# A change to a kernel

A Trainium2 kernel in Tile. Each change is traced through the code before it is run; then its result is given, and at the end why.

## The inputs

From the reference program:

~~~python
D_MODEL = 2048
BATCH = 1
SEQ = 256
DEPTH = 2
N_MIXERS = 2
N_CONV_LAYERS = (DEPTH + 1) // 2
N_DN_LAYERS = DEPTH // 2
CONV_KERNEL = 31
DN_HEAD_K = 128
DN_HEAD_V = 128
DN_NUM_K_HEADS = D_MODEL // DN_HEAD_K
DN_NUM_V_HEADS = 2 * DN_NUM_K_HEADS
DN_KEY_DIM = DN_NUM_K_HEADS * DN_HEAD_K
DN_VALUE_DIM = DN_NUM_V_HEADS * DN_HEAD_V
DN_QKV_DIM = 2 * DN_KEY_DIM + DN_VALUE_DIM
DN_IN_DIM = DN_QKV_DIM + DN_VALUE_DIM + 4 * DN_NUM_V_HEADS
DN_SHORT_CONV = 5
CHUNK = 64
FFN_HIDDEN = ((8 * D_MODEL // 3 + 255) // 256) * 256
RMS_EPS = 1e-6
LN_EPS = 1e-5
kernel_name = "hybrid_conformer_gdn_encoder"
~~~

The reference program's inputs, by name, type and shape:

~~~text
x: float32 [1, 256, 2048]
mix_norm: float32 [2, 2048]
ffn_norm: float32 [2, 2048]
final_norm: float32 [2048]
cv_w_pw1: float32 [1, 2048, 4096]
cv_b_pw1: float32 [1, 4096]
cv_w_dw: float32 [1, 31, 2048]
cv_b_dw: float32 [1, 2048]
cv_ln_g: float32 [1, 2048]
cv_ln_b: float32 [1, 2048]
cv_w_pw2: float32 [1, 2048, 2048]
cv_b_pw2: float32 [1, 2048]
dn_w_in: float32 [1, 2048, 12416]
dn_w_conv: float32 [1, 5, 8192]
dn_a_log: float32 [1, 2, 32]
dn_dt_bias: float32 [1, 2, 32]
dn_norm_w: float32 [1, 128]
dn_w_out: float32 [1, 4096, 2048]
ffn_w_gate_up: float32 [2, 2048, 11264]
ffn_w_down: float32 [2, 5632, 2048]
~~~

## The kernel

This version passes the check below. Parts that the changes do not touch are left out, as marked.

~~~python
from contextlib import ExitStack, nullcontext
import concourse.bass as bass
import concourse.tile as tile
from concourse import mybir
from concourse._compat import with_exitstack
F32 = mybir.dt.float32
F32R = mybir.dt.float32r
AF = mybir.ActivationFunctionType
ALU = mybir.AluOpType
AX = mybir.AxisListType
P = 128
S = 256
D = 2048
KD = D // P
FFN = 5632
KF = FFN // P
NKH = 16
NVH = 32
TAPS = 31
CK = 8
CS = 4
NEG = -1.0e30
PSB = {"lin": 3, "sum": 1, "a": 1, "b": 2, "g": 1}
HP = 550
OUT0 = 26
LAST = 2500
ORDER = "q0 zzz q1 zzzzzzzz q2 v0 q3 zzz v1 q4 v2 q5 zzz v3 q6 v4 q7 zzz v5 v6 zzzz v7 zzzzzzzz".split()
LAG = 6
STEP = 3
CHAIN = 1200
FIRST = 4
SHIFTED = 6
NPE = [5] * 12 + [6, 6, 6, 13]
NPOOL = [11] * 12 + [11, 11, 11, 4]
NDIAG = 16
WP = 800
RAW = 3
HI = 4
XB = 6
FIRSTS = 4
PRE = 4
MORE = 2
PAR = {}
_n = 0
for _name, _w in (
    ("mixn", 2 * KD), ("ffnn", 2 * KD), ("finn", KD), ("bpw1", 2 * KD),
    ("bdw", KD), ("lng", KD), ("lnb", KD), ("bpw2", KD), ("wcv", 64 * 5), ("nw", 1),
    ("alog", 1), ("dtb", 1), ("wdw", KD * TAPS),
):
    PAR[_name] = _n
    _n += _w
NPAR = _n
CST = {}
NRES = PAR["wdw"]
_n = 0
for _name, _w in (
    ("ident", P), ("ones", P), ("le", P), ("ge", P), ("lt", P), ("gt", P), ("maskf", P), ("maskb", P),
    ("sel", 16), ("bmask", 4), ("fm", 1), ("bm", 1), ("sgn", 1), ("mhalf", 1),
    ("eps6", 1), ("eps5", 1),
# ... lines 60 to 62 left out
NCST = _n
def fv(ap, off, *dims):
    return bass.AP(ap.tensor, ap.offset + off, [list(ap.ap[0]), *[list(d) for d in dims]])
class Trunk:
    def __init__(self, ctx, tc, x, par, cst, pw1, pw2, win, wout, gu, dn, out):
# ... lines 68 to 70 left out
        nc = self.nc
        pool = lambda name, **kw: ctx.enter_context(tc.tile_pool(name=name, bufs=1, **kw))
        self.cp = pool("const")
        self.wp = pool("weights")
        self.sp = pool("small")
        self.xp = pool("acts")
        self.ps = pool("psum", space=bass.MemoryType.PSUM)
        self.uid = 0
        self.pending = None
        self.tasks = None
        self.ahead = self.more = None
        self.split_ahead = []
        self.turn = False
        self.parts, self.nsplit = None, 0
        self.cst = self.cp.tile([P, NCST], F32, name="cst_sb")
        self.par = self.cp.tile([P, NRES], F32, name="par_sb")
        self.dram = pool("scratch", space=bass.MemoryType.DRAM)
        self.h_d = self.dram.tile([P, KD, S], F32, name="h_d")
    def new_h(self):
        self.hs = ExitStack()
        hp = self.hs.enter_context(self.tc.tile_pool(name=self.nm("resid"), bufs=1))
        self.h = [hp.tile([P, S], F32, tag=f"h{k}", name=self.nm(f"h{k}")) for k in range(KD)]
    def load_h(self, src, a=0, b=KD):
        for k in range(a, b):
            self.nc.sync.dma_start(self.h[k], src[:, k, :])
    def load_first(self, srcs):
        nc = self.nc
        raws = [self.raw_tile() for _ in range(2 * len(srcs))]
        part = lambda c, a, b: [
            nc.sync.dma_start(raws[c // CK * len(srcs) + i][:, (a + c % CK) * P : (b + c % CK) * P],
                              s[:, (c + a) * P : (c + b) * P]) for i, s in enumerate(srcs)]
        self.load_h(self.x, 0, 1)
        nc.scalar.dma_start(self.par, self.par_d[:, :NRES])
        part(0, 0, CS)
        self.load_h(self.x, 1, CS)
        part(CS, 0, CS)
        self.load_h(self.x, CS, CK)
        part(CK, 0, CK)
        self.load_h(self.x, CK, KD)
        nc.sync.dma_start(self.cst, self.cst_d)
        self.ahead = [raws[: len(srcs)], raws[len(srcs) :]]
    def free_h(self):
        self.hs.close()
    def nm(self, base):
        self.uid += 1
        return f"{base}_{self.uid}"
    def c(self, name, i=0, n=None):
        w = n if n is not None else 1
        return self.cst[:, CST[name] + i : CST[name] + i + w]
    def mat(self, name):
        return self.cst[:, CST[name] : CST[name] + P]
    def p(self, name, i=0):
        return self.par[:, PAR[name] + i : PAR[name] + i + 1]
    def raw_tile(self):
        self.turn = not self.turn
        pool = self.more if self.more is not None and self.turn else self.wp
        return pool.tile([P, CK * P], F32, tag="raw", bufs=RAW, name=self.nm("raw"))
    def raw_weights(self, src, k0, n):
        raw = self.raw_tile()
        self.raw_dma = self.nc.sync.dma_start(raw[:, : n * P], src[:, k0 * P : (k0 + n) * P])
        return raw
    def halves(self, raw, i, n, pool=None):
        nc = self.nc
        r = raw[:, i * P : (i + n) * P]
        self.nsplit += 1
        bufs = XB if pool else HI
        if self.parts is not None and self.nsplit % 3 == 0:
            pool, bufs = self.parts, MORE
        hi, lo = ((pool or self.wp).tile([P, CS * P], F32R, tag=t, bufs=bufs, name=self.nm(t))[:, : n * P] for t in ("hi", "lo"))
        with self.tc.high_priority(WP):
            nc.scalar.copy(hi, r)
            nc.vector.tensor_tensor(lo, r, hi.bitcast(F32), op=ALU.subtract)
        return [(hi[:, x * P : (x + 1) * P], lo[:, x * P : (x + 1) * P]) for x in range(n)]
    def products(self, srcs, kt, acts, wide=False, tags=("lin",), pool=None, order=None):
        nc = self.nc
        order = order or range(kt)
        accs = [self.ps.tile([P, 512], F32, tag=t, bufs=PSB[t], name=self.nm("acc")) for t in tags]
        for k0 in range(0, kt, CK):
            n = min(CK, kt - k0)
            raws = self.ahead.pop(0) if self.ahead else [self.raw_weights(s, k0, n) for s in srcs]
            for i in range(0, n, CS):
                m = min(CS, n - i)
                ws = [self.split_ahead.pop(0) if self.split_ahead else self.halves(r, i, m, pool) for r in raws]
                for x in range(k0 + i, k0 + i + m):
                    k = order[x]
                    a = acts[k]
                    first, last = x == 0, x == kt - 1
                    for acc, w in zip(accs, ws):
                        hi, lo = w[k - k0 - i]
                        if wide:
                            if not first:
                                nc.tensor.matmul(acc[:, S:], lo, a[:, :S], start=False, stop=False)
                            nc.tensor.matmul(acc, hi, a, start=first, stop=last)
                            if first:
                                nc.tensor.matmul(acc[:, S:], lo, a[:, :S], start=False, stop=False)
                        else:
                            nc.tensor.matmul(acc[:, :S], hi, a[:, :S], start=first, stop=False)
                            nc.tensor.matmul(acc[:, :S], hi, a[:, S:], start=False, stop=False)
                            nc.tensor.matmul(acc[:, :S], lo, a[:, :S], start=False, stop=last)
                if self.tasks is not None:
                    self.step()
        if self.pending is not None:
            with self.tc.high_priority(HP):
                self.rstd = self.pending()
            self.pending = None
        return [(acc[:, :S], acc[:, S:]) if wide else acc[:, :S] for acc in accs]
    def spawn(self, task):
        self.tasks.append([self.now, task])
    def step(self):
        self.now += 1
        for t in list(self.tasks):
            if t[0] <= self.now:
                with self.tc.high_priority(CHAIN):
                    n = next(t[1], None)
                if n is None:
                    self.tasks.remove(t)
                else:
                    t[0] = self.now + n
    def linear(self, src, kt, acts, wide=False):
        return self.products([src], kt, acts, wide)[0]
    def split(self, dst, src, eng=None):
        nc = self.nc
        nc.scalar.copy(dst[:, :S], src)
        (eng or nc.vector).tensor_tensor(dst[:, S:], src, dst[:, :S].bitcast(F32), op=ALU.subtract)
    def norm_begin(self):
        self.ss = self.sp.tile([P, S], F32, tag="ss", bufs=2, name=self.nm("ss"))
        self.ss_n = 0
        self.xs = [None] * KD
    def norm_tile(self, k, wname, wi, prep=True, first=None):
# ... lines 200 to 202 left out
        if prep:
            xs = self.xp.tile([P, 2 * S], F32R, tag=f"xs{k}", name=self.nm(f"xs{k}"))
# ... lines 205 to 212 left out
        if self.ss_n:
            sq = (first or self.sp).tile([P, S], F32, tag="m" if first else "sq", bufs=4 if first else 1, name=self.nm("sq"))
        last = not prep and k == KD - 1
# ... lines 216 to 218 left out
        else:
            (nc.vector if last else nc.gpsimd).tensor_tensor(sq, h, h, op=ALU.mult)
        self.rest = sq if last else None
        if last:
            self.warm(AF.Sqrt, self.ss)
        elif self.ss_n:
            (nc.vector if first else nc.gpsimd).tensor_tensor(self.ss, self.ss, sq, op=ALU.add)
        self.ss_n += 1
    def token_sum(self, *ts):
        acc = self.ps.tile([P, S], F32, tag="sum", bufs=PSB["sum"], name=self.nm("tsum"))
        for n, t in enumerate(ts):
            self.nc.tensor.matmul(acc, self.mat("ones"), t, start=(n == 0), stop=(n == len(ts) - 1))
        return acc
    def warm(self, func, after):
        t = self.sp.tile([P, 1], F32, tag="warm", bufs=1, name=self.nm("warm"))
        self.nc.scalar.activation(t, after[:, :1], func)
    def rsqrt(self, src, scale, eps, then=None, out=None):
        nc = self.nc
        r = self.sp.tile([P, S], F32, tag="rstd", bufs=2, name=self.nm("rstd"))
        nc.scalar.activation(r, src, AF.Sqrt, scale=scale, bias=eps)
        if then is not None:
            self.warm(then, r)
        out = r if out is None else out
        nc.vector.reciprocal(out, r)
        return out
    def norm_end(self):
        ss = [self.ss] if self.rest is None else [self.ss, self.rest]
        self.pending = lambda: self.rsqrt(self.token_sum(*ss), 1.0 / D, self.c("eps6"))
    def conv_module(self, next_norm):
        nc, tc, sp = self.nc, self.tc, self.sp
        self.new_h()
        self.load_first([self.pw1[0], self.pw1[KD]])
        with tc.tile_pool(name="conv", bufs=1, reuse_waits="tile") as cv:
            self.norm_begin()
            with tc.high_priority(HP):
                for k in range(KD):
                    self.norm_tile(k, "mixn", 0, first=cv)
            self.norm_end()
            xs = self.xs
            new = lambda tag, bufs: cv.tile([P, S], F32, tag=tag, bufs=bufs, name=self.nm(tag))
            half = TAPS // 2
            wdw = cv.tile([P, KD * TAPS], F32, name="wdw")
            nc.sync.dma_start(wdw, self.par_d[:, NRES:])
            ups = []
            for i in range(4):
                up = cv.tile([P, S + 2 * half], F32, name=f"up{i}")
                nc.gpsimd.memset(up[:, :half], 0.0)
                nc.gpsimd.memset(up[:, half + S :], 0.0)
                ups.append(up)
            us, ds = [], []
            shift = None
            sums = {}
            def add(key, t, n, last):
                if n == 0:
                    tag = "a" if key == "s1" else "sum"
                    sums[key] = self.ps.tile([P, S], F32, tag=tag, bufs=PSB[tag], name=self.nm(key))
                nc.tensor.matmul(sums[key], self.mat("ones"), t, start=(n == 0), stop=last)
            def second(j):
                d = us[j]
                if j < SHIFTED:
                    nc.gpsimd.tensor_tensor(d, d, shift, op=ALU.subtract)
                if j >= FIRST:
                    add("s1", d, j - FIRST, j == KD - 1)
                sq = new("lsq", 2)
                self.sq_done = nc.scalar.activation(sq, d, AF.Square)
                add("s2", sq, j, j == KD - 1)
                ds.append(d)
            for j in range(KD):
                if j == 0:
                    pa, pg = self.products([self.pw1[j], self.pw1[KD + j]], KD, xs, tags=("lin", "lin"))
                else:
                    pa = self.linear(self.pw1[j], KD, xs)
                rstd = self.rstd
                ta, tg = new("ta", 2), new("tg", 2)
                up = ups[j % 4]
                u = up[:, half : half + S]
# ... lines 295 to 297 left out
                with tc.high_priority(LAST if j == KD - 1 else 0):
                    nc.vector.tensor_tensor(tg, pg, rstd, op=ALU.mult)
                    nc.scalar.activation(tg, tg, AF.Sigmoid, bias=self.p("bpw1", KD + j))
                    nc.vector.scalar_tensor_tensor(u, ta, self.p("bpw1", j), tg, op0=ALU.add, op1=ALU.mult)
                    w = lambda t: wdw[:, j * TAPS + t : j * TAPS + t + 1]
                    x = lambda t: up[:, t : t + S]
                    acc = new(f"a{j}", 1)
                    npe, npool = NPE[j], NPOOL[j]
                    own = None
                    if j == KD - 1:
                        own = self.ps.tile([P, S], F32, tag="b", bufs=PSB["b"], name=self.nm("own"))
                    diags = []
                    for t in range(2, 2 + npe):
                        g = cv.tile([P, P], F32, tag="diag", bufs=NDIAG, name=self.nm("diag"))
                        nc.scalar.activation(g, self.mat("ident"), AF.Copy, scale=w(t))
                        diags.append(g)
                    r = [self.ps.tile([P, S], F32, tag=g, bufs=PSB[g], name=self.nm("r")) for g in ("b", "g")]
                    for n, g in enumerate(diags):
                        nc.tensor.matmul(r[0], g, x(2 + n), start=(n == 0), stop=(n == npe - 1))
                    if j < SHIFTED:
                        nc.scalar.activation(r[1], x(1), AF.Copy, scale=w(1))
                    else:
                        nc.vector.scalar_tensor_tensor(r[1], x(1), w(1), shift, op0=ALU.mult, op1=ALU.subtract)
                    nc.scalar.activation(acc, x(0), AF.Identity, scale=w(0), bias=self.p("bdw", j))
                    for t in range(2 + npe, 2 + npe + npool):
                        m = new("m", 4)
                        scaled = nc.scalar.activation(m, x(t), AF.Copy, scale=w(t))
                        nc.gpsimd.tensor_tensor(acc, acc, m, op=ALU.add)
                    rs = (own, r[1]) if own else r
                    for n, t in enumerate(range(2 + npe + npool, TAPS)):
                        o = rs[n % 2]
                        if n == 0 and own:
                            nc.vector.tensor_scalar(o, x(t), w(t), None, op0=ALU.mult)
                        else:
                            nc.vector.scalar_tensor_tensor(o, x(t), w(t), o, op0=ALU.mult, op1=ALU.add)
                    if own:
                        self.more = cv
                        with tc.issue_after(self.raw_dma.ins):
                            raws = [self.raw_weights(self.pw2[c], 0, CK) for c in range(FIRSTS)]
                        pre = [None] * FIRSTS
                        def highs(c):
                            r = raws[c][:, : CS * P]
                            hi, lo = (cv.tile([P, CS * P], F32R, tag=t, bufs=XB, name=self.nm(t)) for t in ("hi", "lo"))
                            nc.scalar.copy(hi, r)
                            pre[c] = (r, hi, lo)
                        def weights(c, after):
                            r, hi, lo = pre[c]
                            with tc.issue_after(after.ins):
                                nc.vector.tensor_tensor(lo, r, hi.bitcast(F32), op=ALU.subtract)
                            pre[c] = [(hi[:, x * P : (x + 1) * P], lo[:, x * P : (x + 1) * P]) for x in range(CS)]
                        with tc.issue_after(scaled.ins):
                            for c in range(PRE):
                                highs(c)
                    if own:
                        part = new("part", 1)
                        nc.vector.tensor_copy(part, own)
                        for o in (r[1], r[0]):
                            t = nc.vector.tensor_tensor(part, o, part, op=ALU.add)
                        weights(0, t)
                        t = nc.vector.tensor_tensor(acc, acc, part, op=ALU.add)
                        weights(1, t)
                        weights(2, t)
                    else:
                        for o in r:
                            nc.vector.tensor_tensor(acc, acc, o, op=ALU.add)
                us.append(acc)
                if j < FIRST:
                    add("s1", acc, j, j == FIRST - 1)
                if j == KD - 1:
                    self.warm(AF.Sqrt, tg)
                if j == FIRST - 1:
                    shift = new("shift", 1)
                    nc.scalar.activation(shift, sums["s1"], AF.Copy, scale=1.0 / (FIRST * P))
                    for i in range(FIRST):
                        second(i)
                elif j >= FIRST:
                    second(j)
            dm, dq, var = new("dm", 1), new("dq", 1), new("var", 1)
            lr, ml = (self.ps.tile([P, S], F32, tag="b", bufs=PSB["b"], name=self.nm("ln")) for _ in range(2))
            order = range(KD)
            ys = [cv.tile([P, 2 * S], F32R, tag=f"y{j}", name=self.nm("y")) for j in order]
            with tc.high_priority(HP), tc.manual_schedule(engines={mybir.EngineType.DVE, mybir.EngineType.Activation}):
                nc.vector.tensor_scalar(dm, sums["s1"], 1.0 / D, None, op0=ALU.mult)
                nc.scalar.activation(dq, sums["s1"], AF.Square, scale=1.0 / D)
                known = nc.vector.scalar_tensor_tensor(var, sums["s2"], 1.0 / D, dq, op0=ALU.mult, op1=ALU.subtract)
                rt = self.sp.tile([P, S], F32, tag="rstd", bufs=2, name=self.nm("rstd"))
                nc.scalar.activation(rt, var, AF.Sqrt, scale=1.0, bias=self.c("eps5"))
                self.warm(AF.Silu, rt)
                nc.vector.reciprocal(lr, rt)
                nc.vector.tensor_tensor(ml, dm, lr, op=ALU.mult)
                for n in range(KD + 4):
                    if n < KD:
                        nc.vector.tensor_tensor(ds[n], ds[n], lr, op=ALU.mult)
                    if 0 <= n - 1 < KD:
                        d = ds[n - 1]
                        ml_done = nc.vector.tensor_tensor(d, d, ml, op=ALU.subtract)
                        ml_done = ml_done if n < 5 else ml_kept
                        ml_kept = ml_done
                        nc.scalar.activation(d, d, AF.Silu, scale=self.p("lng", n - 1), bias=self.p("lnb", n - 1))
                    if 0 <= n - 2 < KD:
                        nc.scalar.copy(ys[n - 2][:, :S], ds[n - 2])
                    if 0 <= n - 4 < KD:
                        y = ys[n - 4]
                        nc.vector.tensor_tensor(y[:, S:], ds[n - 4], y[:, :S].bitcast(F32), op=ALU.subtract)
            self.norm_begin()
            weights(3, known)
            with tc.issue_after(ml_done.ins):
                self.ahead, self.split_ahead = [raws], pre[:PRE]
                first = self.products(self.pw2[:FIRSTS], KD, ys, wide=True, tags=("lin", "lin", "lin", "g", "a")[:FIRSTS], pool=cv, order=order)
            self.more = None
            self.turn = False
            for j in range(KD):
                a0, a1 = first[j] if j < FIRSTS else self.linear(self.pw2[j], KD, ys, wide=True)
                nc.vector.scalar_tensor_tensor(
                    self.h[j], a0, self.p("bpw2", j), self.h[j], op0=ALU.add, op1=ALU.add)
                nc.vector.tensor_tensor(self.h[j], a1, self.h[j], op=ALU.add)
                self.norm_tile(j, *next_norm)
            self.norm_end()
    def ffn(self, layer, next_norm, prep=True, store=False):
        nc, tc, sp = self.nc, self.tc, self.sp
        xs = self.xs
        with tc.tile_pool(name=f"ffn{layer}", bufs=1, reuse_waits="tile") as fp:
            hid = []
            for j in range(KF):
                self.more = fp if j > 1 else None
                new = lambda tag: fp.tile([P, S], F32, tag=tag, bufs=2, name=self.nm(tag))
                g0, g1 = self.linear(self.gu[layer, j], KD, xs, wide=True)
                rstd = self.rstd
                tg, tu, hf = new("tg"), new("tu"), new("hf")
                nc.scalar.copy(tg, g1)
                nc.vector.tensor_tensor(tg, g0, tg, op=ALU.add)
                nc.vector.tensor_tensor(tg, tg, rstd, op=ALU.mult)
                nc.scalar.activation(tg, tg, AF.Silu)
                nc.gpsimd.tensor_tensor(tg, tg, rstd, op=ALU.mult)
                u0, u1 = self.linear(self.gu[layer, KF + j], KD, xs, wide=True)
                nc.scalar.copy(tu, u1)
                nc.vector.tensor_tensor(tu, u0, tu, op=ALU.add)
                nc.vector.tensor_tensor(hf, tu, tg, op=ALU.mult)
                hs = fp.tile([P, 2 * S], F32R, tag=f"hs{j}", name=self.nm("hs"))
                self.split(hs, hf)
                hid.append(hs)
            self.norm_begin()
            for j in range(KD):
                for acc in self.linear(self.dn[layer, j], KF, hid, wide=True):
                    nc.vector.tensor_tensor(self.h[j], acc, self.h[j], op=ALU.add)
                if store:
                    nc.sync.dma_start(self.h_d[:, j, :], self.h[j])
                self.norm_tile(j, *next_norm, prep=prep)
            self.more = None
            self.norm_end()
    def deltanet(self, next_norm):
# ... lines 449 to 451 left out
        self.c_d = dram.tile([NVH, 2 * S], F32, name="c_d")
        self.a_d = [dram.tile([P, 1024], F32, name=f"a_d{v}") for v in range(NVH)]
        self.z_d = [dram.tile([P, S], F32, name=f"z_d{v}") for v in range(NVH)]
        self.y_d = [dram.tile([P, S], F32, name=f"y_d{v}") for v in range(NVH)]
        G = NKH // 2
        with (tc.tile_pool(name="dn0", bufs=1, reuse_waits="tile") as d0,
              tc.tile_pool(name="dn1", bufs=1, reuse_waits="tile") as d1):
# ... lines 459 to 462 left out
            self.v, self.gated, self.inv, self.rt, self.heads_done = {}, 0, {}, {}, [False] * G
            xd = {}
            for what in ORDER:
                n = int(what[1:]) if what[0] in "qv" else 0
                if what[0] == "q":
                    self.dn_qk(n, xd)
                elif what[0] == "v":
                    for i in range(4 * n, 4 * n + 4):
# ... lines 471 to 481 left out
        with (tc.tile_pool(name="out0", bufs=1, reuse_waits="tile") as o0,
              tc.tile_pool(name="out1", bufs=1, reuse_waits="tile") as o1):
            ys = []
            for v in range(NVH):
                y = o0.tile([P, S], F32, tag="y", bufs=4, name=self.nm("y"))
                nc.sync.dma_start(y, self.y_d[v])
                t = (o0 if v < OUT0 else o1).tile([P, 2 * S], F32R, tag=f"ys{v}", name=self.nm("ys"))
                self.split(t, y)
                ys.append(t)
            self.norm_begin()
            first = self.products(self.wout[:3], NVH, ys, wide=True, tags=("lin", "lin", "lin"))
            for j in range(KD):
                for acc in first[j] if j < 3 else self.linear(self.wout[j], NVH, ys, wide=True):
                    nc.vector.tensor_tensor(self.h[j], acc, self.h[j], op=ALU.add)
                self.norm_tile(j, *next_norm)
            self.norm_end()
    DN = {
        "t": (S, 2), "u": (S, 2), "th": (S, 2), "s2": (S, 3), "qk": (S, 4), "sq": (S, 2), "kk": (4 * P, 1), "kq": (4 * P, 1),
        "cb": (2 * S, 2), "e": (768, 2), "am": (1024, 2), "ar": (1024, 2), "zr": (S, 4), "xd": (16 * P, 2),
        "w0": (1024, 1), "pd": (1024, 1), "F": (256, 1), "pb": (16 * P, 2), "z32": (8 * P, 1), "z64": (8 * P, 1), "bl": (8 * 64, 1),
        "w1s": (S, 2), "w2s": (S, 2), "rx": (S, 2), "ot": (S, 4), "on": (S, 2), "v": (S, 6),
        "stk": (1024, 1), "tri": (1024, 1), "na": (1, 1), "nwh": (1, 1), "dg": (128, 1), "cr": (64, 1),
        "os": (8, 2), "rt": (24, 4), "rs": (S, 1),
    }
    EARLY = {"stk", "tri", "z32", "z64", "bl", "xd", "w0", "pd", "F", "cb", "e", "am", "kk", "kq", "qk", "rs", "sq"}
    def d(self, tag, rows=P):
        n, bufs = self.DN[tag]
        pool = self.d0 if tag in self.EARLY else self.d1
        return pool.tile([rows, n], F32, tag=tag, bufs=bufs, name=self.nm(tag))
    def pst(self, tag, rows=P):
        n, bufs = S if tag in ("b", "sum") else 4 * P, PSB[tag]
        return self.ps.tile([rows, n], F32, tag=tag, bufs=bufs, name=self.nm("ps" + tag))
    def dn_setup(self):
        nc = self.nc
        self.filled = False
        self.S, self.T = self.d("stk"), self.d("tri")
# ... lines 518 to 527 left out
    def dn_gates(self):
        nc = self.nc
        V = nc.vector
        acc = self.linear(self.win[96], KD, self.xs)
        y, e, r, s, m, q = self.d("t"), self.d("u"), self.d("th"), self.d("s2"), self.d("th"), self.d("s2")
        V.tensor_tensor(y, acc, self.rstd, op=ALU.mult)
        V.tensor_scalar(y, y, self.c("sgn"), self.p("dtb"), op0=ALU.mult, op1=ALU.add)
        V.scalar_tensor_tensor(e, y, -1.0, y, op0=ALU.mult, op1=ALU.max)
        nc.scalar.activation(e, e, AF.Exp, scale=-1.0)
        V.tensor_scalar(m, y, 0.0, None, op0=ALU.max)
        V.tensor_scalar(r, e, 2.0, None, op0=ALU.add)
# ... lines 539 to 548 left out
        for b in range(2):
            nc.tensor.transpose(tp[:, b * P : (b + 1) * P], m[:, b * P : (b + 1) * P], self.mat("ident"))
        gt = self.d("v")
        nc.scalar.copy(gt, tp)
        gt = gt.rearrange("p (b r) -> p b r", b=2)
        mats = (self.mat("le"), self.mat("ge"))
        ct = self.pst("b")
        for d in range(2):
# ... lines 557 to 579 left out
        acc = self.linear(self.win[n], KD, self.xs)
        t, u = self.d("t"), self.d("u")
        w = lambda i: self.p("wcv", n * 5 + i)
        nc.vector.tensor_tensor(t, acc, self.rstd, op=ALU.mult)
        nc.scalar.activation(u, t, AF.Copy, scale=w(2))
# ... lines 585 to 590 left out
    def silu2(self, u, tag):
        nc = self.nc
        th, s2 = self.d("th"), self.d(tag)
        nc.scalar.activation(th, u, AF.Tanh, scale=0.5)
        nc.vector.scalar_tensor_tensor(s2, th, 1.0, u, op0=ALU.add, op1=ALU.mult)
        return s2
    def dn_qk(self, g, xd):
        nc = self.nc
        act, sqs = [], []
        self.spawn(self.dn_norm(g, act, sqs, xd))
        for r in range(4):
            s2 = self.short_conv((r % 2) * NKH + 2 * g + r // 2)
            sq = self.d("sq")
            nc.scalar.activation(sq, s2, AF.Square)
            act.append(s2)
            sqs.append((self.now, sq))
    def dn_norm(self, g, act, sqs, xd):
        nc = self.nc
        ss = None
# ... lines 610 to 638 left out
    def dn_front(self, g, qk, xds):
        nc = self.nc
        xd = xds[g] = self.d("xd")
        for h in range(2):
# ... lines 643 to 655 left out
            for w in range(2):
# ... lines 657 to 679 left out
                nc.sync.dma_start(self.a_d[v], a)
    def dn_fill(self, x, xd):
        while self.filled:
            yield 1
        self.filled = x == 1
        for q in range(4):
            pr = slice(32 * q, 32 * q + 32)
            for d in range(2):
                blocks = fv(xd[pr], d * 8 * P + 32 * q, (2 * P, 4), (P, 2), (1, 32))
                self.nc.scalar.activation(fv(self.S[pr], 32 * (16 * x + 2 * d), (128, 4), (32, 2), (1, 32)), blocks, AF.Copy, scale=-1.0)
            yield 1
    def dn_lanes(self, inv):
        nc = self.nc
        V, S, T = nc.vector, self.S, self.T
# ... lines 694 to 696 left out
        def turned(dst, src):
            for a in range(0, 32, 8):
                nc.scalar.activation(nt(dst, a, 8), tr(src, a, 8), AF.Copy, scale=bm)
# ... lines 700 to 705 left out
        at = lambda r, c: c * 32 + r
        R = S
        V.tensor_copy(fv(T, at(0, 1), (66, 16)), fv(L, at(0, 1), (66, 16)))
        F = self.d("F")
# ... lines 710 to 720 left out
        for s in (4, 8, 16):
            for p in range(16 // s):
                b = 2 * s * p
                F = self.d("F")
# ... lines 725 to 750 left out
    def dn_inverse(self, x, xd, tt, tb):
        nc = self.nc
        V, A = nc.vector, nc.scalar
        z32, z64, bl, pb = self.z32, self.z64, self.bl, self.pb[x]
        rows = lambda a, n: slice(32 * a, 32 * (a + n))
        copy = lambda dst, src: A.copy(dst, src)
# ... lines 757 to 770 left out
        def each(lhs, rhs, n, es=range(8)):
            o = self.pst("a")
            for m, e in enumerate(es):
                nc.tensor.matmul(o[:, m * n : (m + 1) * n], lhs[:, e * P : (e + 1) * P], rhs(e), start=True, stop=True)
            return o
# ... lines 776 to 789 left out
        for d in range(2):
            r = rows(2 * d, 2)
            A.copy(blocks(z64, r, 64 * (1 - d), 64), fv(o[r], 0, (64, 8), (1, 64)))
        yield STEP
        for h in range(2):
            o = each(z64, lambda e: fv(pb, (4 * (e // 2) + e % 2) * P + 64, (2 * P - 64, 2), (1, 64)), P, range(4 * h, 4 * h + 4))
            for d in range(2):
                r = rows(2 * d, 2)
                V.tensor_copy(pbv(r, d, 64 * (1 - d), 64, 2 * h, 2), fv(o[r], 64 * d, (2 * P, 2), (P, 2), (1, 64)))
            yield STEP
    def dn_heads(self, g):
        nc = self.nc
        blk = lambda t, m: t[:, m * P : (m + 1) * P]
        while g not in self.inv or (g and not self.heads_done[g - 1]) or any(4 * g + i not in self.v for i in range(4)):
            yield 1
        pb, rt = self.inv.pop(g), self.rt.pop(g)
        ot, os = [None] * 4, self.d("os")
        def two(terms):
            o = self.pst("b")
            for b, (l, r) in enumerate(terms):
                nc.tensor.matmul(blk(o, b), l, r, start=True, stop=True)
            return o
        def head(i):
            v = self.v.pop(4 * g + i)
            inv = lambda m: blk(pb, 4 * i + m)
            ar = self.d("ar")
            nc.sync.dma_start(ar, self.a_d[4 * g + i])
            w1, w2, rx = self.d("w1s"), self.d("w2s"), self.d("rx")
            nc.scalar.copy(w1, two(((inv(0), blk(v, 0)), (inv(3), blk(v, 1)))))
            yield
            o = two(((blk(ar, 7), blk(w1, 1)), (blk(ar, 6), blk(w1, 0))))
            nc.vector.tensor_tensor(rx, v, o[:, :S], op=ALU.subtract)
            yield
            nc.scalar.copy(w2, two(((inv(2), blk(rx, 0)), (inv(1), blk(rx, 1)))))
            yield
            fa, ba, fb, bb = blk(w1, 0), blk(w2, 0), blk(w2, 1), blk(w1, 1)
            o = self.pst("b")
            for b, terms in ((0, ((1, fa), (3, ba), (5, bb))), (1, ((0, fa), (2, fb), (4, bb)))):
                for n, (l, r) in enumerate(terms):
                    nc.tensor.matmul(blk(o, b), blk(ar, l), r, start=(n == 0), stop=(n == 2))
            t = self.d("ot")
            nc.scalar.copy(t, o[:, :S])
            for b in range(2):
                nc.scalar.activation(blk(o, b), blk(t, b), AF.Square, accum_out=os[:, 2 * i + b : 2 * i + b + 1])
            ot[i] = t
            yield
        for h in range(2):
            for _ in zip(head(2 * h), head(2 * h + 1)):
                yield STEP
        self.heads_done[g] = True
        osv, rq = fv(os, 0, (4, 2), (2, 2), (1, 2)), fv(rt, 8, (2, 2), (0, 2), (4, 2))
        nc.vector.tensor_tensor(osv, osv, rq, op=ALU.mult)
        nc.vector.tensor_tensor(osv, osv, rq, op=ALU.mult)
        nc.vector.tensor_scalar(os, os, P ** -2.0, self.c("eps6"), op0=ALU.mult, op1=ALU.add)
        nc.gpsimd.tensor_tensor(os, os, self.c("mhalf").broadcast_to([P, 8]), op=ALU.pow)
        nc.vector.tensor_tensor(osv, osv, rq, op=ALU.mult)
        for i in range(4):
            for b in range(2):
                nc.scalar.activation(blk(ot[i], b), blk(ot[i], b), AF.Copy, scale=os[:, 2 * i + b : 2 * i + b + 1])
        zs = []
        for i in range(4):
            while self.gated <= 4 * g + i:
                yield 1
            zs.append(self.d("zr"))
            nc.sync.dma_start(zs[i], self.z_d[4 * g + i])
        yield STEP + 1
        for i in range(4):
            tp = self.pst("b")
            for b in range(2):
                nc.tensor.transpose(blk(tp, b), blk(ot[i], b), self.mat("ident"))
            on = self.d("on")
            nc.scalar.activation(on, tp, AF.Copy, scale=self.nwh)
            z = zs[i]
            nc.vector.tensor_tensor(z, on, z, op=ALU.mult)
            nc.sync.dma_start(self.y_d[4 * g + i], z)
            yield 1
    def dn_v(self, n):
        self.spawn(self.dn_turn(n, self.short_conv(2 * NKH + n), self.now + LAG))
    def dn_turn(self, n, s2, at):
        nc = self.nc
        while self.now < at or n // 4 not in self.rt:
            yield 1
        tp = self.pst("g")
        for b in range(2):
            nc.tensor.transpose(tp[:, b * P : (b + 1) * P], s2[:, b * P : (b + 1) * P], self.mat("ident"))
        v, rt = self.d("v"), self.rt[n // 4]
        for b in range(2):
            c = slice(b * P, (b + 1) * P)
            i = 16 + 4 * b + n % 4 // 2 * 2 + 1
            nc.scalar.activation(v[:, c], tp[:, c], AF.Copy, scale=rt[:, i : i + 1])
        self.v[n] = v
    def dn_gate(self, n):
        nc = self.nc
        acc = self.linear(self.win[64 + n], KD, self.xs)
        z = self.d("t")
        nc.vector.tensor_tensor(z, acc, self.rstd, op=ALU.mult)
        nc.sync.dma_start(self.z_d[n], self.silu2(z, "s2"))
    def finish(self):
        nc = self.nc
        for k in range(KD):
            nc.scalar.activation(self.h[k], self.h[k], AF.Copy, scale=self.p("finn", k))
        own = self.ps.tile([P, S], F32, tag="b", bufs=PSB["b"], name=self.nm("own"))
        ss = [self.ss, self.rest]
        self.rsqrt(self.token_sum(*ss), 1.0 / D, self.c("eps6"), None, own)
        rstd = self.sp.tile([P, S], F32, tag="rstd", bufs=2, name=self.nm("rstd"))
        nc.scalar.copy(rstd, own)
        for k in range(KD):
            o = self.h[k]
            if k % 4 == 1:
                nc.gpsimd.tensor_tensor(o, o, rstd, op=ALU.mult)
            else:
                nc.vector.tensor_tensor(o, o, own, op=ALU.mult)
            (nc.sync if k % 2 else nc.scalar).dma_start(self.out[:, k, :], o)
        self.free_h()
@with_exitstack
def trunk_kernel(ctx: ExitStack, tc: tile.TileContext, x, par, cst, pw1, pw2, win, wout, gu, dn, out):
    t = Trunk(ctx, tc, x, par, cst, pw1, pw2, win, wout, gu, dn, out)
    t.conv_module(("ffnn", 0))
    t.ffn(0, ("mixn", KD), store=True)
    t.deltanet(("ffnn", KD))
    t.ffn(1, ("finn", 0), prep=False)
    t.finish()
def constants():
# ... lines 913 to 915 left out
    a, b = i[:, None], i[None, :]
    put = lambda name, v: c.__setitem__((slice(None), slice(CST[name], CST[name] + v.shape[1])), v)
    put("ident", (a == b) * np.float32(1))
    put("ones", np.ones((P, P), np.float32))
# ... lines 920 to 930 left out
    put("sel", np.tile(np.eye(4, dtype=np.float32).reshape(1, 16), (P, 1)))
# ... lines 932 to 962 left out
def kernel(**inputs):
# ... lines 964 to 968 left out
    args = [
        nc.dram_tensor(f"in_{n}", a.shape, mybir.dt.from_np(a.dtype), kind="ExternalInput").ap()
        for n, a in arrays.items()
    ]
    args.append(nc.dram_tensor("out_0", (P, KD, S), F32, kind="ExternalOutput").ap())
# ... lines 974 to 979 left out
~~~

## The check

Each version is built for the chip and then run in the instruction-level simulator with its race detector on. The run must end, and the outputs must be finite and agree with the reference within bounds. A version can fail by a data race, a semaphore race, a deadlock, NaN or inf, wrong values, a read of memory that it has not written, or a refusal by the build. The simulator fills memory that was never written with NaN and refuses most reads of bytes that still belong to an earlier tile. Tile gives a tile its slot at its first write; tiles of one tag take their slots in the order in which the code first writes them, while other ready work may be reordered; a deadlock over slots is found when the kernel is built.

## Change 1, to the kernel above

~~~diff
--- before.py
+++ after.py
@@ -30,15 +30,16 @@
 CHAIN = 1200
 FIRST = 4
 SHIFTED = 6
-NPE = [5] * 12 + [6, 6, 6, 13]
-NPOOL = [11] * 12 + [11, 11, 11, 4]
+NPE = [5] * 12 + [6, 6, 6, 12]
+NPOOL = [11] * 12 + [11, 11, 11, 6]
 NDIAG = 16
 WP = 800
 RAW = 3
 HI = 4
-XB = 6
-FIRSTS = 4
-PRE = 4
+XB = 7
+FIRSTS = 5
+PRE = 5
+FILL = 0
 MORE = 2
 PAR = {}
 _n = 0
@@ -80,6 +81,7 @@
         self.tasks = None
         self.ahead = self.more = None
         self.split_ahead = []
+        self.more_raw, self.five = RAW, None
         self.turn = False
         self.parts, self.nsplit = None, 0
         self.cst = self.cp.tile([P, NCST], F32, name="cst_sb")
@@ -123,8 +125,11 @@
         return self.par[:, PAR[name] + i : PAR[name] + i + 1]
     def raw_tile(self):
         self.turn = not self.turn
+        if self.five is not None:
+            self.turn = self.five % 5 in (1, 3)
+            self.five += 1
         pool = self.more if self.more is not None and self.turn else self.wp
-        return pool.tile([P, CK * P], F32, tag="raw", bufs=RAW, name=self.nm("raw"))
+        return pool.tile([P, CK * P], F32, tag="raw", bufs=self.more_raw if pool is self.more else RAW, name=self.nm("raw"))
     def raw_weights(self, src, k0, n):
         raw = self.raw_tile()
         self.raw_dma = self.nc.sync.dma_start(raw[:, : n * P], src[:, k0 * P : (k0 + n) * P])
@@ -272,7 +277,7 @@
                 if n == 0:
                     tag = "a" if key == "s1" else "sum"
                     sums[key] = self.ps.tile([P, S], F32, tag=tag, bufs=PSB[tag], name=self.nm(key))
-                nc.tensor.matmul(sums[key], self.mat("ones"), t, start=(n == 0), stop=last)
+                self.summed = nc.tensor.matmul(sums[key], self.mat("ones"), t, start=(n == 0), stop=last)
             def second(j):
                 d = us[j]
                 if j < SHIFTED:
@@ -331,7 +336,7 @@
                         else:
                             nc.vector.scalar_tensor_tensor(o, x(t), w(t), o, op0=ALU.mult, op1=ALU.add)
                     if own:
-                        self.more = cv
+                        self.more, self.five, self.more_raw = cv, 0, 2
                         with tc.issue_after(self.raw_dma.ins):
                             raws = [self.raw_weights(self.pw2[c], 0, CK) for c in range(FIRSTS)]
                         pre = [None] * FIRSTS
@@ -340,31 +345,29 @@
                             hi, lo = (cv.tile([P, CS * P], F32R, tag=t, bufs=XB, name=self.nm(t)) for t in ("hi", "lo"))
                             nc.scalar.copy(hi, r)
                             pre[c] = (r, hi, lo)
-                        def weights(c, after):
+                        def weights(c, after=None):
                             r, hi, lo = pre[c]
-                            with tc.issue_after(after.ins):
+                            with tc.issue_after(after.ins) if after else nullcontext():
                                 nc.vector.tensor_tensor(lo, r, hi.bitcast(F32), op=ALU.subtract)
                             pre[c] = [(hi[:, x * P : (x + 1) * P], lo[:, x * P : (x + 1) * P]) for x in range(CS)]
                         with tc.issue_after(scaled.ins):
+                            self.warm(AF.Sqrt, tg)
                             for c in range(PRE):
                                 highs(c)
                     if own:
                         part = new("part", 1)
                         nc.vector.tensor_copy(part, own)
                         for o in (r[1], r[0]):
-                            t = nc.vector.tensor_tensor(part, o, part, op=ALU.add)
+                            nc.vector.tensor_tensor(part, o, part, op=ALU.add)
+                        t = nc.vector.tensor_tensor(acc, acc, part, op=ALU.add)
                         weights(0, t)
-                        t = nc.vector.tensor_tensor(acc, acc, part, op=ALU.add)
                         weights(1, t)
-                        weights(2, t)
                     else:
                         for o in r:
                             nc.vector.tensor_tensor(acc, acc, o, op=ALU.add)
                 us.append(acc)
                 if j < FIRST:
                     add("s1", acc, j, j == FIRST - 1)
-                if j == KD - 1:
-                    self.warm(AF.Sqrt, tg)
                 if j == FIRST - 1:
                     shift = new("shift", 1)
                     nc.scalar.activation(shift, sums["s1"], AF.Copy, scale=1.0 / (FIRST * P))
@@ -383,28 +386,38 @@
                 rt = self.sp.tile([P, S], F32, tag="rstd", bufs=2, name=self.nm("rstd"))
                 nc.scalar.activation(rt, var, AF.Sqrt, scale=1.0, bias=self.c("eps5"))
                 self.warm(AF.Silu, rt)
+                weights(2)
                 nc.vector.reciprocal(lr, rt)
                 nc.vector.tensor_tensor(ml, dm, lr, op=ALU.mult)
-                for n in range(KD + 4):
+                mul = lambda n: n < KD and nc.vector.tensor_tensor(ds[n], ds[n], lr, op=ALU.mult)
+                def sub(n):
                     if n < KD:
-                        nc.vector.tensor_tensor(ds[n], ds[n], lr, op=ALU.mult)
-                    if 0 <= n - 1 < KD:
-                        d = ds[n - 1]
-                        ml_done = nc.vector.tensor_tensor(d, d, ml, op=ALU.subtract)
-                        ml_done = ml_done if n < 5 else ml_kept
-                        ml_kept = ml_done
-                        nc.scalar.activation(d, d, AF.Silu, scale=self.p("lng", n - 1), bias=self.p("lnb", n - 1))
-                    if 0 <= n - 2 < KD:
-                        nc.scalar.copy(ys[n - 2][:, :S], ds[n - 2])
-                    if 0 <= n - 4 < KD:
-                        y = ys[n - 4]
-                        nc.vector.tensor_tensor(y[:, S:], ds[n - 4], y[:, :S].bitcast(F32), op=ALU.subtract)
+                        self.begun = nc.vector.tensor_tensor(ds[n], ds[n], ml, op=ALU.subtract)
+                        nc.scalar.activation(ds[n], ds[n], AF.Silu, scale=self.p("lng", n), bias=self.p("lnb", n))
+                        nc.scalar.copy(ys[n][:, :S], ds[n])
+                def low(n):
+                    nc.vector.tensor_tensor(ys[n][:, S:], ds[n], ys[n][:, :S].bitcast(F32), op=ALU.subtract)
+                mul(0)
+                sub(0)
+                mul(1)
+                sub(1)
+                weights(3)
+                low(0)
+                mul(2)
+                sub(2)
+                weights(4)
+                low(1)
+                for n in range(2, KD):
+                    mul(n + 1)
+                    sub(n + 1)
+                    low(n)
+                    if n == 2:
+                        begun = self.begun
             self.norm_begin()
-            weights(3, known)
-            with tc.issue_after(ml_done.ins):
+            with tc.issue_after(begun.ins):
                 self.ahead, self.split_ahead = [raws], pre[:PRE]
                 first = self.products(self.pw2[:FIRSTS], KD, ys, wide=True, tags=("lin", "lin", "lin", "g", "a")[:FIRSTS], pool=cv, order=order)
-            self.more = None
+            self.more, self.more_raw, self.five = None, RAW, None
             self.turn = False
             for j in range(KD):
                 a0, a1 = first[j] if j < FIRSTS else self.linear(self.pw2[j], KD, ys, wide=True)
@@ -497,7 +510,7 @@
             self.norm_end()
     DN = {
         "t": (S, 2), "u": (S, 2), "th": (S, 2), "s2": (S, 3), "qk": (S, 4), "sq": (S, 2), "kk": (4 * P, 1), "kq": (4 * P, 1),
-        "cb": (2 * S, 2), "e": (768, 2), "am": (1024, 2), "ar": (1024, 2), "zr": (S, 4), "xd": (16 * P, 2),
+        "cb": (2 * S, 2), "e": (768, 2), "am": (1024, 2), "ar": (1024, 2), "zr": (S, 1), "xd": (16 * P, 2),
         "w0": (1024, 1), "pd": (1024, 1), "F": (256, 1), "pb": (16 * P, 2), "z32": (8 * P, 1), "z64": (8 * P, 1), "bl": (8 * 64, 1),
         "w1s": (S, 2), "w2s": (S, 2), "rx": (S, 2), "ot": (S, 4), "on": (S, 2), "v": (S, 6),
         "stk": (1024, 1), "tri": (1024, 1), "na": (1, 1), "nwh": (1, 1), "dg": (128, 1), "cr": (64, 1),
@@ -846,20 +859,17 @@
         for i in range(4):
             for b in range(2):
                 nc.scalar.activation(blk(ot[i], b), blk(ot[i], b), AF.Copy, scale=os[:, 2 * i + b : 2 * i + b + 1])
-        zs = []
+        yield STEP + 1
         for i in range(4):
             while self.gated <= 4 * g + i:
                 yield 1
-            zs.append(self.d("zr"))
-            nc.sync.dma_start(zs[i], self.z_d[4 * g + i])
-        yield STEP + 1
-        for i in range(4):
             tp = self.pst("b")
             for b in range(2):
                 nc.tensor.transpose(blk(tp, b), blk(ot[i], b), self.mat("ident"))
             on = self.d("on")
             nc.scalar.activation(on, tp, AF.Copy, scale=self.nwh)
-            z = zs[i]
+            z = self.d("zr")
+            nc.sync.dma_start(z, self.z_d[4 * g + i])
             nc.vector.tensor_tensor(z, on, z, op=ALU.mult)
             nc.sync.dma_start(self.y_d[4 * g + i], z)
             yield 1
~~~

### Trace

1. Hunks in order.
   - Constants: the last channel group gets `NPE` 12 and `NPOOL` 6; `XB` 7, `FIRSTS` 5, `PRE` 5. `FILL` is read by no printed line.
   - `__init__`: `more_raw` and `five`.
   - `raw_tile`: a modulo-5 pool choice, and a buffer count that depends on the pool.
   - `add`: stores `self.summed`.
   - Own block: five raw tiles; `weights` with optional `after`; the Sqrt warm moved ahead of `highs`; `weights(0)` and `weights(1)` after the final acc add.
   - LayerNorm block: `weights(2)`, `(3)`, `(4)` inside the manual schedule; the loop rewritten as `mul`/`sub`/`low`; `begun` replaces `ml_done`.
   - `products`: five accumulators, tags lin, lin, lin, g, a.
   - `DN`: `zr` goes from 4 buffers to 1. `dn_heads` loads z inside the last loop.

2. Taps for j = 15. PE covers t = 2..13 (12 diags, `NDIAG` 16). Pool covers 14..19. `range(20, 31)` gives n = 0..10. Taps 0 and 1 go to acc and r[1]. Every tap 0..30 occurs once. n = 0 writes `own` with `tensor_scalar` before any read of it; n = 1 adds into r[1], already written by tap 1. The PE stop flag is at n = 11 = npe - 1. The sum is complete.

3. Raw tiles. `five` = 0..4 gives turn F, T, F, T, F: wp, cv, wp, cv, wp. That is 3 in wp (`RAW` 3) and 2 in cv (`more_raw` 2), so all five first-half tiles can be live at once. The second chunk has `five` = 5..9 and the same pattern, so raw 5 follows raws[0] in wp and raw 6 follows raws[1] in cv. Could one tag be asked for with two counts in one pool? The cv raw tag is used only while `self.more` is cv, always with 2. wp gets `RAW` since `pool is self.more` is false there. `self.more, self.more_raw, self.five = None, RAW, None` restores all of it before the remaining linears and the ffn, whose pool therefore sees 3.

4. Space in cv. hi and lo tiles are 512 * 4 = 2048 bytes per partition. One more of each adds 4096. The raw tile is 4096 bytes and cv holds one fewer, which takes 4096 away. Net growth is 0 bytes. In deltanet, `zr` loses 3 * 1024 bytes.

5. hi/lo slots. Five pre tiles take 5 of 7. `split_ahead` holds five entries, and group 0 pops exactly one per raw. Group 1 (`i` = 4) calls `halves` five times with `pool=cv`: c = 0, 1 take the free slots, and c = 2 takes that of pre[0], released by the x = 3 matmul. That matmul precedes it in code and needs ys[3] and the pre tiles. Does anything it needs stand behind the blocked write? ys[3]'s low half is written in the manual block, before `products` in code, and depends on no group 1 tile. No cycle. The first writes of lo run `weights` 0, 1, 2, 3, 4 and then group 1, in tile order.

6. `begun`. The old `ml_done` kept the value of n = 4, the subtract of ds[3]. The new one is stored at n == 2 after `sub(3)`, the same subtract. The edge binds only DVE instructions and points backward in code.

7. `weights` without `after`. `nullcontext` is imported. The conditional expression covers the whole context manager. `pre[c]` is still the triple (r, hi, lo) when each call arrives, since each c is converted once: 0 and 1 in the own block, 2, 3 and 4 later. The hi data come from `highs(c)` on ScalarE, earlier in code. All five are converted before `pre[:PRE]` is taken.

8. PSUM. Banks are 3+1+1+2+1 = 8, unchanged. The new user is acc[4] on tag a, in the slot of the second sums["s1"]. The readers of that sum are `dm` (DVE) and `dq` (ScalarE), both before `products`; the slot's release carries those waits to the first matmul. That matmul has start=True, so by the Trainium skill's PSUM page it clears the bits of the bank and overwrites, leaving no leftover from s1. Tag g held r[1], whose last reader is the `part` add. Output is 512 fp32, exactly one bank. At j = 4, `first[4]` is read and the slot freed well before deltanet's `pst("a")`. lr and ml need both b slots: own and r[0] are read into `part` earlier.

9. LayerNorm order by hand. mul 0, sub 0, mul 1, sub 1, w3, low 0, mul 2, sub 2, w4, low 1; n = 2: mul 3, sub 3, low 2; middle n = 8: mul 9, sub 9, low 8; n = 15: `mul(16)` yields False, `sub(16)` skips, low 15. Each index 0..15 gets mul, sub and low once. `sub` issues Silu, then the copy to the high half; `low` reads both results. The Vector page says DRAIN does not make a same-engine read-after-write safe; mul(n) then sub(n) is such a pair on ds[n], a tracked tile dependency for which Tile generates the semaphore. lr and ml lie in PSUM while ds is in SBUF, so each op has one PSUM input.

10. Warm. `self.warm(AF.Sqrt, tg)` reads tg of j = 15, written by the Sigmoid above. Its output is a throwaway tile. No duplicate name arises, because `nm` counts.

11. `zr` with one buffer. In the old code four z were live across a yield; one slot would stall there. Now each iteration does load, multiply and store with no yield between, so z(i+1) waits only for z(i)'s store, already issued in code. The guard `while self.gated <= 4 * g + i` still precedes the read of z_d; the increment of `gated` is in left-out lines, untouched.

12. Could the moved waits hold `ot` past the next head group? Heads g+1 may start once `heads_done[g]` is set, and write `ot` (4 slots) nine steps later. If T is the step of heads_done, the old transposes came at max(T, all gated) + 4 + i. New ones come at T + 4 + i, or at the step where gated passes i. That is never later than before, so the `ot` releases do not move behind a g+1 write. `on` and tag b are consumed in the same step.

13. `nsplit` now counts one fewer `halves` call in conv (59 against 60 for pw2), shifting which split goes to `parts`. Any phase puts one in three there; of every three successive splits while `parts` is set, 2 go to wp (`HI` 4) and 1 to parts (`MORE` 2). This closes for any phase. Where `parts` is set lies in left-out lines.

14. Weighing. No fault was found. The riskiest new access is the fifth accumulator on tag a after s1, closed by the reads of `sums["s1"]` in `dm` and `dq` before `products`, and by start=True. The remaining doubt is the manual schedule's interplay with the new `weights` calls, and the shifted step timing in deltanet. The forecast is that it passes.

Verdict before the run: it passes the check (chance of passing: 82 in 100).

### Result

The version passed the check.

## Why change 1 passed

A near version deadlocked:

~~~text
DeadlockException: Deadlock detected!
Tile raw_826_3997 (needed by I-3998, InstDMACopy from kernel.py::132) is waiting for a slot of tag 'raw' of pool 'conv' (bufs=2); all of that tag's slots are held by raw_822_3989, raw_824_3993.
Tile acc_857_4159 (needed by I-4166, InstMatmult from kernel.py::165) is waiting for a slot of tag 'lin' of pool 'psum' (bufs=3); all of that tag's slots are held by acc_807_3884, acc_808_3885, acc_809_3886.
Tile raw_876_4247 (needed by I-4248, InstDMACopy from kernel.py::132) is waiting for a slot of tag 'raw' of pool 'weights' (bufs=3); all of that tag's slots are held by raw_823_3991, raw_825_3995, raw_871_4221.
[cut]
~~~

From that version to this one (the hunks that bear on the fault; 6 others are left out):

~~~diff
--- before.py
+++ after.py
@@ -82,5 +82,5 @@
         self.ahead = self.more = None
         self.split_ahead = []
-        self.more_raw = RAW
+        self.more_raw, self.five = RAW, None
         self.turn = False
         self.parts, self.nsplit = None, 0
@@ -126,4 +126,7 @@
     def raw_tile(self):
         self.turn = not self.turn
+        if self.five is not None:
+            self.turn = self.five % 5 in (1, 3)
+            self.five += 1
         pool = self.more if self.more is not None and self.turn else self.wp
         return pool.tile([P, CK * P], F32, tag="raw", bufs=self.more_raw if pool is self.more else RAW, name=self.nm("raw"))
@@ -334,5 +337,5 @@
                             nc.vector.scalar_tensor_tensor(o, x(t), w(t), o, op0=ALU.mult, op1=ALU.add)
                     if own:
-                        self.more, self.turn, self.more_raw = cv, True, 2
+                        self.more, self.five, self.more_raw = cv, 0, 2
                         with tc.issue_after(self.raw_dma.ins):
                             raws = [self.raw_weights(self.pw2[c], 0, CK) for c in range(FIRSTS)]
~~~

The weak point is the second chunk of the five-source `products` call. In code the first-half splits of all five sources come before any second-half split, so by the first-write order of `hi` and `lo` no second half can be split without all five raws. Conv has two raw slots and weights has three.

In the near version `turn` starts True and flips at each call. Chunk one goes weights, conv, weights, conv, weights. Chunk two then goes conv, weights, conv, weights, conv, which needs three conv slots. The message shows this: raw_826 waits with `bufs=2`, held by raw_822 and raw_824, while raw_823 and raw_825 sit in weights. The slots of raw_822 and raw_824 are freed only after their second halves are split. Those `hi`/`lo` tiles are first written behind the first-half split of raw_826, so the cycle closes. acc_807 to acc_809 stay unfinished and hold `lin`, which blocks acc_857; the wait of raw_876 likely follows.

`self.turn = self.five % 5 in (1, 3)` restarts the pattern for each chunk: three in weights, two in conv. Each raw then replaces the one of the same source. The rule is slots per tag plus first-write order. It comes from the code and the check's text, and the message confirms the held slots.

The trace in hindsight. The forecast was right. Step 3 decided it: it ran `five` over 0..4 and 5..9 and found the same split, two in conv and three in weights. It did not say what plain alternation would do with an odd number of sources, and step 14 named the fifth accumulator as the riskiest access instead. Steps 11 and 13 leaned on left-out lines, for the increment of `gated` and for where `parts` is set. The pass settles, for the build and simulator, the doubts about the manual schedule and the deltanet timing; a chip was not run.

To carry over. When a joint accumulation over several sources draws its load buffers alternately from two pools, count the slots for every chunk, not just the first: an odd number of sources swaps the pools' shares in the next chunk.
